# A change to a kernel

A Trainium2 kernel in raw Bass. Each change is traced through the code before it is run; then its result is given, and at the end why.

## The inputs

From the reference program:

~~~python
D_MODEL = 1024
BATCH = 1
SEQ = 128
DEPTH = 2
DEC_BATCH = 1
DEC_SEQ = 1024
PAST_LEN = 128
GRID_W = 64
HEAD_DIM = 64
ROPE_PAIRS = HEAD_DIM // 4
ROPE_THETA = 10000.0
Q_BLOCK = 128
EPS = 1e-6
DA_HEADS = 4
DA_VDIM = 2 * HEAD_DIM
DA_QK_W = DA_HEADS * 2 * HEAD_DIM
DA_W = DA_HEADS * DA_VDIM
ML_HEADS = 4
ML_DIM = 128
ML_W = ML_HEADS * ML_DIM
ML_CHUNK = 128
N_GATES = 2 * 2 * ML_HEADS
EVEN_WIDTHS = (DA_QK_W, DA_QK_W, DA_W, ML_W, ML_W, ML_W, ML_W, N_GATES)
EVEN_IN = 2 * DA_QK_W + DA_W + 4 * ML_W + N_GATES
MIX_W = DA_W + ML_W
GQA_Q_HEADS = 16
GQA_KV_HEADS = 4
GQA_GROUP = GQA_Q_HEADS // GQA_KV_HEADS
ODD_WIDTHS = (GQA_Q_HEADS * HEAD_DIM, GQA_KV_HEADS * HEAD_DIM, GQA_KV_HEADS * HEAD_DIM)
ODD_IN = (GQA_Q_HEADS + 2 * GQA_KV_HEADS) * HEAD_DIM
D_FF = -(-8 * D_MODEL // (3 * 256)) * 256
N_EVEN = (DEPTH + 1) // 2
N_ODD = DEPTH // 2
F32 = jnp.float32
kernel_name = 'hybrid_flow_diffattn_mlstm_gqa_step'
~~~

The reference program's inputs, by name, type and shape:

~~~text
x_prompt: float32 [1, 128, 1024]
x_sample: float32 [1, 1024, 1024]
c: float32 [1, 1024]
cache_da_k: float32 [1, 1, 128, 4, 2, 64]
cache_da_v: float32 [1, 1, 128, 4, 128]
state_mlstm_C: float32 [1, 1, 2, 4, 128, 128]
state_mlstm_n: float32 [1, 1, 2, 4, 128]
state_mlstm_m: float32 [1, 1, 2, 4]
cache_gqa_k: float32 [1, 1, 128, 4, 64]
cache_gqa_v: float32 [1, 1, 128, 4, 64]
c_ctx: float32 [1024]
norm1: float32 [2, 1024]
norm2: float32 [2, 1024]
w_mod: float32 [2, 1024, 6144]
b_mod: float32 [2, 6144]
w_in_even: float32 [1, 1024, 3600]
b_gate_even: float32 [1, 2, 2, 4]
qk_gain_even: float32 [1, 2, 2, 64]
lam_even: float32 [1, 4, 64]
da_norm_even: float32 [1, 128]
ml_norm_even: float32 [1, 128]
w_out_even: float32 [1, 1024, 1024]
w_in_odd: float32 [1, 1024, 1536]
qk_gain_odd: float32 [1, 2, 64]
w_out_odd: float32 [1, 1024, 1024]
w_ffn_in: float32 [2, 1024, 5632]
w_ffn_out: float32 [2, 2816, 1024]
~~~

## The kernel

This version passes the check below. Parts that the changes do not touch are left out, as marked.

~~~python
from contextlib import ExitStack
import numpy as np
import concourse.bass as bass
from concourse import mybir
F32 = mybir.dt.float32
F32R = mybir.dt.float32r
ACT = mybir.ActivationFunctionType
ALU = mybir.AluOpType
AX = mybir.AxisListType
P = 128
D = 1024
KB = D // P
NT = 9
# ... lines 14 to 19 left out
UNITS = 6
# ... lines 21 to 26 stand in the diff
ML_D = 128
# ... lines 28 to 30 left out
_SIZES = [("ident", P), ("mask_fwd", P), ("mask_bwd", P), ("cos", NL * 32), ("sin", NL * 32),
# ... lines 32 to 40 left out
class Link:
    def __init__(self, eng, sem, base=0):
        self.eng, self.sem, self.base, self.n = eng, sem, base, 0
# ... lines 44 to 47 left out
class Program:
    def __init__(self, nc, t):
        self.nc, self.t = nc, t
        self.stack = ExitStack()
        self.sems, self.counting, self.cleared = [], [], []
        self.n_buf = 0
    def sem(self, name):
        if self.cleared:
            handle = self.cleared.pop()
        else:
            handle = self.stack.enter_context(self.nc.semaphore(name + f"_{len(self.sems)}"))
            self.sems.append(handle)
        self.counting.append(handle)
        return handle
    def clear_semaphores(self):
        handles = self.counting
        self.counting = []
        self.cleared += handles
        with self.nc.Block() as block:
            @block.sync
            def _(sync):
                for h in handles[0::4]:
                    sync.sem_clear(h)
            @block.scalar
            def _(act):
                for h in handles[1::4]:
                    act.sem_clear(h)
            @block.vector
            def _(dve):
                for h in handles[2::4]:
                    dve.sem_clear(h)
            @block.gpsimd
            def _(pool):
                for h in handles[3::4]:
                    pool.sem_clear(h)
    def sb(self, stack, name, shape, dt=F32):
        self.n_buf += 1
        return stack.enter_context(self.nc.sbuf_tensor(f"{name}_{self.n_buf}", shape, dt))
    def ps(self, stack, name, shape):
        self.n_buf += 1
        return stack.enter_context(self.nc.psum_tensor(f"{name}_{self.n_buf}", shape, F32))
# ... lines 89 to 91 left out
    def load_parameters(self):
        nc = self.nc
        loaded, own, silu = self.sem("par_loaded"), self.sem("par_vector"), self.sem("par_scalar")
        lam = self.par("lam").rearrange("p (a b) -> p a b", a=4)
        with ExitStack() as s:
# ... lines 97 to 99 left out
            with nc.Block() as block:
# ... lines 101 to 104 left out
                def _(act):
# ... lines 106 to 108 left out
                    nc.scalar.activation(exps[:], dots[:], ACT.Exp).then_inc(silu, 1)
                @block.vector
                def _(dve):
                    link = Link(dve, own)
                    dve.wait_ge(loaded, 16)
                    link(nc.vector.tensor_tensor(prod[:], lam[:, 0:4:2, :], lam[:, 1:4:2, :], ALU.mult))
                    link(nc.vector.tensor_reduce(dots[:], prod[:], AX.X, ALU.add))
                    dve.wait_ge(silu, 2)
                    link(nc.vector.memset(self.map_weight[:, 0:1], 1.0))
                    link(nc.vector.tensor_tensor(self.map_weight[:, 1:2], exps[:, 1:2], exps[:, 0:1], ALU.subtract))
                    link(nc.vector.tensor_scalar(self.map_weight[:, 1:2], self.map_weight[:, 1:2], -LAM_INIT, None, ALU.add))
                    link(nc.vector.tensor_scalar(self.par("da_norm"), self.par("da_norm"), 1.0 - LAM_INIT, None, ALU.mult))
                @block.gpsimd
                def _(pool):
# ... lines 123 to 135 stand in the diff
                n = i - self.first
                if n >= self.slots:
# ... lines 138 to 163 stand in the diff
        return nc.vector.scalar_tensor_tensor(out=self.norm_scale[layer][which][:], in0=self.mod[layer][:, 24 * which + 8:24 * which + 16, :],
                                              scalar=1.0, in1=gain[:, :, None].broadcast_to([P, KB, 2]), op0=ALU.add, op1=ALU.mult)
    class Ahead:
        def __init__(self, program, stack, name, pieces, width, sources):
            self.raw = program.sb(stack, name, [P, pieces, width])
            self.loaded = [program.sem(f"{name}_loaded{i}") for i in range(pieces)]
            self.sources = sources
# ... lines 171 to 177 stand in the diff
        first = layer == 0 and which == 0
        keep = layer == 1 and which == 0
        groups = [(0, 1), (1, 4), (5, 4)]
        items = [(t0, n, k) for t0, n in groups for k in range(KB)]
        loaded = [self.sem(f"x_loaded{t}") for t in range(NT)] if first else []
        stored = self.sem("x_stored")
        squared, rms, normed, turned = (self.sem(f"norm_{x}") for x in ("squared", "rms", "normed", "turned"))
        scaled, split, rpow, gate_turned, gate_read = (self.sem(f"norm_{x}") for x in ("scaled", "split", "pow", "gate_turned", "gate_read"))
        x = self.x
        NB, NH = 4, 3
        mod_own = self.sem("norm_mod_own")
        with ExitStack() as s:
            xn = self.sb(s, "x_normed", [P, NT, D])
            ss = self.sb(s, "x_squares", [P, NT])
            rstd = self.sb(s, "x_rstd", [P, NT])
            h = self.sb(s, "h_scaled", [P, NH, 512])
# ... lines 194 to 201 stand in the diff
                    if first:
                        for t in range(NT):
                            sync.dma_start(x[:, t], self.t["x"][:, t]).then_inc(loaded[t], 16)
                        pieces.load(sync, MOD_FIRST)
                    if ahead is not None:
                        ahead.start(sync)
                    if keep:
                        sync.dma_start(self.t["x_kept"], x[:]).then_inc(stored, 16)
                        sync.wait_ge(stored, 16)
                @block.scalar
                def _(act):
                    def squares(group):
                        t0, cnt = group
                        for t in range(t0, t0 + cnt):
                            if first:
                                act.wait_ge(loaded[t], 16)
                            nc.scalar.activation(xn[:, t], x[:, t], ACT.Square, accum_out=ss[:, t:t + 1]).then_inc(squared, 1)
                    def scale_and_shift(which_group):
                        for n in range(which_group * KB, (which_group + 1) * KB):
                            t0, cnt, k = items[n]
                            act.wait_ge(turned, n + 1)
                            if n >= NH:
                                act.wait_ge(split, 2 * (n - NH + 1))
                            c = 0 if t0 == 0 else 1
                            nc.scalar.activation(h[:, n % NH, 0:cnt * P], bank[:, n % NB, 0:cnt * P], ACT.Identity,
                                                 scale=scale[:, k, c:c + 1], bias=shift[:, k, c:c + 1]).then_inc(scaled, 1)
                    squares(groups[0])
# ... lines 229 to 234 stand in the diff
                        squares(groups[2])
# ... lines 236 to 243 left out
                def _(dve):
                    def normalise(i):
                        t0, cnt = groups[i]
                        dve.wait_ge(squared, t0 + cnt)
                        nc.vector.tensor_scalar(ss[:, t0:t0 + cnt], ss[:, t0:t0 + cnt], 1.0 / D, EPS, ALU.mult, ALU.add).then_inc(rms, 1)
# ... lines 249 to 251 left out
                    def split_parts(which_group):
                        for n in range(which_group * KB, (which_group + 1) * KB):
# ... lines 254 to 256 left out
                            nc.vector.tensor_copy(hi, h[:, n % NH, 0:cnt * P]).then_inc(split, 1)
                            dve.wait_ge(split, 2 * n + 1)
                            nc.vector.tensor_tensor(self.lo[k // 4][:, k % 4, t0 * P:(t0 + cnt) * P], h[:, n % NH, 0:cnt * P],
                                                    hi.bitcast(F32), ALU.subtract).then_inc(split, 1)
                    if gate_out is not None:
                        for n in range(4):
                            dve.wait_ge(gate_turned, n + 1)
                            nc.vector.tensor_copy(gate_out[:, n // 2, 512 * (n % 2):512 * (n % 2) + 512], gbank[:, n]).then_inc(gate_read, 1)
                    normalise(0)
# ... lines 266 to 273 stand in the diff
                    if not first:
# ... lines 275 to 278 left out
                def _(pe):
                    for n in range(4 if gate_out is not None else 0):
                        for j in range(4):
                            k = 4 * (n % 2) + j
# ... lines 283 to 289 stand in the diff
                        if n >= NB:
                            pe.wait_ge(scaled, n - NB + 1)
                        for j in range(cnt):
                            mm = nc.tensor.transpose(bank[:, n % NB, j * P:(j + 1) * P],
                                                     xn[:, t0 + j, k * P:(k + 1) * P], self.ident)
                        mm.then_inc(turned, 1)
    def gate_rows(self, layer, which, out, ahead):
        nc = self.nc
        gate = self.mod[layer][:, 24 * which + 16:24 * which + 24, :]
        turned, read, read_odd = self.sem("gate_turned"), self.sem("gate_read"), self.sem("gate_read_odd")
# ... lines 300 to 323 left out
    def project(self, weights, chunks, out=None, residual=None, normed=(), ahead=None):
        nc = self.nc
        RAW = 2 if residual is None else 1
# ... lines 327 to 329 left out
        OB = NT if out is not None else 2
        squared, summed, powed, scaled, gained, roped, own = (self.sem("qk_" + x) for x in
            ("squared", "summed", "pow", "scaled", "gained", "roped", "vector"))
        stored = [self.sem(f"tile_stored{i}") for i in range(OB)]
# ... lines 334 to 345 left out
        with ExitStack() as s:
            raw = self.sb(s, "w_raw", [P, RAW, 4 * 512]) if ahead is None else ahead.raw
# ... lines 348 to 350 left out
            if normed:
# ... lines 352 to 354 left out
                total = self.sb(s, "qk_sums", [P, 8])
# ... lines 356 to 358 left out
            with nc.Block() as block:
                @block.sync
                def _(sync):
# ... lines 362 to 365 left out
                    if residual is not None:
                        src = self.t["x"] if residual["first"] else self.t["x_kept"]
# ... lines 368 to 471 left out
                def _(dve):
# ... lines 473 to 511 left out
                    def body(c, parity, again):
# ... lines 513 to 524 left out
                        for t in range(NT):
# ... lines 526 to 528 left out
                            else:
                                cols = slice(c * 512, (c + 1) * 512)
                                slot = (c * NT + t) % OB
# ... lines 532 to 543 left out
        loaded, raw = ahead.loaded, ahead.raw
# ... lines 545 to 548 left out
        stored = self.sem("y_stored")
# ... lines 550 to 590 left out
                        def turn(j):
                            u, nxt = TURN[j]
                            if nxt:
                                act.wait_ge(up_sum if u % 2 else gate_sum, g * 2 + u // 2 + 1)
                            elif not first:
                                act.wait_ge(y_sum, g * 18)
                            make(g * (UNITS // RAW) + (4 + j) // RAW + 1, (4 + j) % RAW, u)
# ... lines 598 to 710 left out
        RING = 4
# ... lines 712 to 801 left out
            def __init__(self, t, h, ctx):
                self.t, self.h, self.ctx = t, h, ctx
                self.groups, self.blocks = (1, 1) if ctx else (3, 3)
                self.chunks, self.width = (1, P) if ctx else (3, CW)
                self.n = t * M + h
                self.s = self.n * 2 if ctx else (t - 1) * (6 * M) + (2 * M + 6 * h)
                self.bank = (2 * h if ctx else 6 * h) % 4
                self.tr = self.n if ctx else (t - 1) * (3 * M) + (M + 3 * h)
                self.ring = h if ctx else M + 3 * h
                self.slot = h % 2
# ... lines 812 to 865 left out
                    def load(t, h):
                        heads = src[0, t] if isinstance(t, int) else src[0, bass.ds(t, 1)].rearrange("a p x -> p (a x)")
                        heads = heads[:, P * h:P * h + P].rearrange("p (m d) -> p m d", d=HD)
                        for j in range(2):
                            sync.dma_start(qd[:, h, :, j], heads).then_inc(q_loaded[h], 16)
# ... lines 871 to 936 left out
                    def turn(v, i):
                        if v is None or i >= v.groups:
                            return
                        if i == 0:
                            pe.wait_ge(mixed, v.n + 1)
                        if not (v.ctx and v.h < 2):
                            pe.wait_ge(pt_lo, v.tr + (i - 1))
                        for b in range(v.blocks):
                            k = i * v.blocks + b
                            mm = nc.tensor.transpose(tbank[:, (v.ring + i) % 2, b * P:(b + 1) * P],
                                                     first_map[:, v.slot, k * P:(k + 1) * P], self.ident)
                        mm.then_inc(pt_turned, 1)
# ... lines 949 to 1114 left out
    def grouped_queries(self, src, keys, values):
# ... lines 1116 to 1126 left out
            def __init__(self, t, g, ctx):
                self.t, self.g, self.ctx = t, g, ctx
                self.blocks = 1 if ctx else NB
                self.chunks, self.width = (1, P) if ctx else (3, CW)
                self.n = t * M + g
                self.heads = self.n * M
                self.s = self.n * M if ctx else (t - 1) * (3 * M * M) + (M * M + 3 * M * g)
                self.tr = self.n if ctx else (t - 1) * (M * NB) + (M + NB * g)
                self.ring = g if ctx else M + NB * g
                self.sums = self.n * M if ctx else (t - 1) * (3 * M * M) + (M * M + 3 * M * g)
                self.slot = g % 2
# ... lines 1138 to 1162 left out
        with ExitStack() as s2:
# ... lines 1164 to 1180 left out
            with nc.Block() as block:
                @block.sync
                def _(sync):
                    def load(t, g):
                        heads = src[g // 2, t] if isinstance(t, int) else src[g // 2, bass.ds(t, 1)].rearrange("a p x -> p (a x)")
                        heads = heads[:, 256 * (g % 2):256 * (g % 2) + 256].rearrange("p (h d) -> p h d", d=HD)
                        for j in range(2):
                            sync.dma_start(qd[:, g, :, j], heads).then_inc(q_loaded[g], 16)
# ... lines 1189 to 1195 left out
                def _(pool):
# ... lines 1197 to 1211 left out
                    def split_output(w):
                        pool.wait_ge(o_read, w.n + 1)
                        cols = slice(w.t * P, (w.t + 1) * P) if isinstance(w.t, int) else bass.ds(w.t * P, P)
                        half, mine = w.g // 2, slice(2 * w.g % 4, 2 * w.g % 4 + 2)
# ... lines 1216 to 1226 left out
                def _(pe):
# ... lines 1228 to 1250 left out
                    def turn(v, i, nxt):
                        if v is None or i >= v.blocks:
                            return
                        if i == 0:
                            pe.wait_ge(scaled, v.heads + M)
                            if nxt is not None:
                                pe.wait_ge(q_lo, nxt.n + 1)
                        bank_free(v, i)
                        for m in range(M):
                            mm = nc.tensor.transpose(tbank[:, (v.ring + i) % 3, m * P:(m + 1) * P],
                                                     probs[:, v.slot, m, i * P:(i + 1) * P], self.ident)
                        mm.then_inc(pt_turned, 1)
# ... lines 1263 to 1317 left out
                def _(act):
# ... lines 1319 to 1321 left out
                    def exps(x, m, w):
                        act.wait_ge(m_done, x.heads + m + 1)
                        for c in range(x.chunks):
                            if m == 0 and w is not None:
                                act.wait_ge(pt_turned, w.tr + (1 if w.ctx else 3 * c + 3))
                            nc.scalar.activation(probs[:, x.slot, m, c * x.width:(c + 1) * x.width],
                                                 sbank[:, (m * x.chunks + c) % 4, 0:x.width], ACT.Exp,
                                                 bias=nb[:, m % 2:m % 2 + 1], scale=-1.0,
# ... lines 1330 to 1367 left out
                def _(dve):
# ... lines 1369 to 1396 left out
                    def take_output(w):
# ... lines 1398 to 1401 left out
                        nc.vector.tensor_tensor(oT[HD:P], obank[0:HD, 1:M:2], low_part[:, 1:M:2], ALU.add).then_inc(o_read, 1)
                    def step(x, v, w, nxt):
# ... lines 1404 to 1415 left out
                            take_output(w)
# ... lines 1417 to 1429 stand in the diff
            wg_lo = self.sb(s, "gate_weights_lo", [P, KB * P], F32R)
# ... lines 1431 to 1436 left out
            mp = self.sb(s, "m_before", [R, NT])
# ... lines 1438 to 1444 stand in the diff
                    link = Link(dve, own)
# ... lines 1446 to 1452 left out
                    bias = self.par("b_gate")
# ... lines 1454 to 1487 left out
                    for t in range(NT):
                        dve.wait_ge(cols_turned, t + 1)
                        src = cb[:, t % 2, 0:NQ * R].rearrange("p (q r) -> p q r", q=NQ)
                        nc.vector.tensor_copy(self.gate_cols[:, t, :, 0, :], src[:, :, 0:4])
                        nc.vector.tensor_copy(self.gate_cols[:, t, :, 1, :], src[:, :, 32:36]).then_inc(cols_read, 1)
                @block.scalar
                def _(act):
                    act.wait_ge(loaded, 16)
                    nc.scalar.activation(wg_hi[:], wg[:], ACT.Copy).then_inc(w_hi, 1)
                    act.wait_ge(own, self.n_abs)
# ... lines 1498 to 1505 stand in the diff
                    pool.memset(m[:], 0.0)
                    pool.memset(row[:], 0.0).then_inc(row_zero, 1)
# ... lines 1508 to 1514 stand in the diff
                    sync.wait_ge(stored, 32)
                @block.tensor
                def _(pe):
                    pe.wait_ge(w_lo, 1)
                    for k in range(KB):
                        wh, wl = wg_hi[:, k * P:(k + 1) * P], wg_lo[:, k * P:(k + 1) * P]
                        for w, tokens in ((wh, self.hi), (wh, self.lo), (wl, self.hi)):
                            for n in range(3):
# ... lines 1523 to 1529 stand in the diff
                            pe.wait_ge(cols_read, t - 1)
# ... lines 1531 to 1537 stand in the diff
        s = ExitStack()
        kk = self.sb(s, "ml_k", [P, NT, H * W])
        vv = self.sb(s, "ml_v", [P, NT, H, AUG])
        qT = self.sb(s, "ml_qT", [P, NT, H * P])
# ... lines 1542 to 1549 stand in the diff
        with ExitStack() as s2:
            q = self.sb(s2, "ml_q", [P, 2, H * W])
            kT = self.sb(s2, "ml_kT", [P, 2, H * P])
            qb = self.ps(s2, "ml_q_bank", [P, 2, 512])
            kb = self.ps(s2, "ml_k_bank", [P, 2, 512])
            sb_ = self.ps(s2, "ml_s_bank", [P, 2, 512])
            with nc.Block() as block:
                @block.sync
                def _(sync):
                    for t in range(NT):
                        if t >= 2:
                            sync.wait_ge(turned, t - 1)
                        sync.dma_start(q[:, t % 2], src[3, t]).then_inc(q_loaded[t % 2], 16)
                        sync.dma_start(kk[:, t], src[4, t]).then_inc(q_loaded[t % 2], 16)
# ... lines 1564 to 1570 stand in the diff
                    pool.memset(vv[:, :, :, W:AUG], 1.0)
# ... lines 1572 to 1576 left out
                def _(pe):
# ... lines 1578 to 1586 left out
                    for t in range(NT):
# ... lines 1588 to 1591 left out
                        for h in range(H):
                            cols = slice(h * P, (h + 1) * P)
                            nc.tensor.transpose(qb[:, t % 2, cols], q[:, t % 2, cols], self.ident)
                            mm = nc.tensor.transpose(kb[:, t % 2, cols], kk[:, t, cols], self.ident)
# ... lines 1596 to 1609 stand in the diff
                        dve.wait_ge(turned, t + 1)
# ... lines 1611 to 1623 left out
        with ExitStack() as s2:
# ... lines 1625 to 1638 left out
            halves = lambda x: x.rearrange("p (a b) e -> p a b e", a=2)
# ... lines 1640 to 1644 left out
            def over_turns(body):
                for i, turn in enumerate(turns):
                    body(turn, turns[i + 1] if i + 1 < 2 * NT else None, turns[i - 1] if i > 0 else None)
            with nc.Block() as block:
                @block.sync
                def _(sync):
                    sync.wait_ge(state_done, 2)
# ... lines 1652 to 1658 stand in the diff
                        if not first:
# ... lines 1660 to 1675 left out
                    def add(n, d, tile, first):
# ... lines 1677 to 1693 left out
                def _(pe):
# ... lines 1695 to 1701 left out
                    def body(turn, nxt, last):
# ... lines 1703 to 1705 left out
                        if not first:
# ... lines 1707 to 1711 left out
                                                      start=True, stop=True)
# ... lines 1713 to 1719 stand in the diff
                            mm = nc.tensor.matmul(ab[:, h // 2, h % 2, 0:AUG], pt[:, d, h * P:(h + 1) * P], v(h), start=True, stop=True)
# ... lines 1721 to 1723 left out
                            pe.wait_ge(state_done, n)
# ... lines 1725 to 1731 stand in the diff
                def _(act):
                    def weights(n, d, tile, first):
                        act.wait_ge(arg_done, n + 1)
                        for h in range(H):
                            cols = slice(h * P, (h + 1) * P)
                            nc.scalar.activation(wt[:, d, cols], arg[:, d, cols], ACT.Exp, bias=col[:, d, A, h:h + 1]).then_inc(w_done, 1)
# ... lines 1738 to 1743 stand in the diff
                def _(dve):
                    def weight_arg(n, d, tile, first):
                        mask = self.par("mask_fwd" if d == 0 else "mask_bwd")
                        dve.wait_ge(r_turned, n + 1)
                        nc.vector.scalar_tensor_tensor(out=arg[:, d].rearrange("p (h t) -> p h t", h=H), in0=rb[:].rearrange("p (h t) -> p h t", h=H),
                                                       scalar=-1.0, in1=mask[:, None, :].broadcast_to([P, H, P]),
                                                       op0=ALU.mult, op1=ALU.add).then_inc(arg_done, 1)
# ... lines 1751 to 1753 left out
                    def body(turn, nxt, last):
# ... lines 1755 to 1774 left out
                        nc.vector.tensor_tensor(hn[:, d], num[:, :, 0:W], den[:, 2, :, None].broadcast_to([P, H, W]), ALU.mult).then_inc(h_turn, 1)
                        dve.wait_ge(upd_done, n + 1)
                        upd = ub[:, :, :, 0:AUG]
                        if first:
                            nc.vector.tensor_copy(halves(CT[:, d]), upd).then_inc(state_done, 1)
                        else:
                            dve.wait_ge(pool_state, n - 1)
                            nc.vector.tensor_tensor(halves(CT[:, d]), halves(CT[:, d]), upd, ALU.add).then_inc(state_done, 1)
                    weight_arg(*turn_of(0, 0))
# ... lines 1784 to 1790 stand in the diff
        with ExitStack() as s2:
# ... lines 1792 to 1797 stand in the diff
                    for t in range(NT):
# ... lines 1799 to 1806 stand in the diff
                        mine = slice(t * H, (t + 1) * H)
# ... lines 1808 to 1811 left out
                        pool.tensor_tensor(gate, gate, self.par("ml_norm")[:, None, :].broadcast_to([P, H, W]), ALU.mult).then_inc(gained, 1)
                @block.scalar
                def _(act):
                    for t in range(NT):
                        nc.scalar.activation(ST[:, t], hs[:, t].rearrange("p h w -> p (h w)"), ACT.Square).then_inc(squared, 1)
                    for t in range(NT):
                        act.wait_ge(o_loaded[t % RING], 16 * (t // RING + 1))
                        nc.scalar.activation(og[:, t % RING], og[:, t % RING], ACT.Sigmoid).then_inc(sig, 1)
                        if t > 0:
# ... lines 1821 to 1826 stand in the diff
                @block.vector
                def _(dve):
                    link = Link(dve, own)
                    def mean_squares(t):
# ... lines 1831 to 1833 left out
                        nc.vector.tensor_scalar(st[:, 1, mine], st[:, 0, mine], 1.0 / W, EPS, ALU.mult, ALU.add).then_inc(summed, 1)
# ... lines 1835 to 1840 left out
                    for t in range(NT):
# ... lines 1842 to 1845 left out
                        link(nc.vector.tensor_tensor(hs[:, t], hs[:, t], r[:, :, None].broadcast_to([P, H, W]), ALU.mult))
                        dve.wait_ge(gained, t + 1)
                        nc.vector.tensor_tensor(hs[:, t].rearrange("p h w -> p (h w)"), hs[:, t].rearrange("p h w -> p (h w)"), og[:, t % RING],
                                                ALU.mult).then_inc(ready, 1)
# ... lines 1850 to 1858 stand in the diff
                    dve.wait_ge(mod_own, 5)
                @block.tensor
                def _(pe):
                    for t in range(NT):
                        pe.wait_ge(ready, t + 1)
                        if t >= 2:
                            pe.wait_ge(lo_done, t - 1)
# ... lines 1866 to 1874 stand in the diff
        self.params = self.sb(s, "params", [P, N_PAR])
        self.ident = self.par("ident")
        self.silu_cond = self.sb(s, "silu_cond", [P, 2 * KB])
# ... lines 1878 to 1880 left out
        self.mod = [self.sb(s, f"mod{i}", [P, 48, 2]) for i in range(2)]
        self.norm_scale = [[self.sb(s, f"norm_scale{i}{j}", [P, KB, 2]) for j in range(2)] for i in range(2)]
        self.hi, self.lo = [None, None], [None, None]
        with s:
# ... lines 1885 to 1891 stand in the diff
                    with ExitStack() as s3:
# ... lines 1893 to 1907 stand in the diff
                self.clear_semaphores()
                self.norm(1, 0)
            gain = self.par("gain_odd")
            self.project(t["w_in_odd"], 3, out=t["mixer_in"],
# ... lines 1912 to 1919 left out
    def half_layer(self, layer, w_out, first):
        with ExitStack() as s:
            gate = self.sb(s, "gate_tokens", [P, 2, D])
            ahead = self.Ahead(self, s, "w_raw", 1, 4 * 512, [w_out[0, 0]])
            self.gate_rows(layer, 0, gate, ahead)
            self.project(w_out, 2, residual=dict(gate=gate, first=first), ahead=ahead)
        with ExitStack() as s:
            gate = self.sb(s, "gate_tokens", [P, 2, D])
            ahead = self.Ahead(self, s, "ff_raw", 2, D, [self.t["w_ffn"][layer, 0, u] for u in range(2)])
            self.norm(layer, 1, gate_out=gate, ahead=ahead)
            self.feed_forward(layer, gate, ahead)
_IN = ["par", "x", "w_mod", "w_in_even", "w_gates", "w_out_even", "w_in_odd", "w_out_odd", "w_ffn",
# ... lines 1932 to 1938 stand in the diff
    f = lambda x: np.ascontiguousarray(x, dtype=np.float32)
    cols = {}
    n = np.arange(P)
    cols["ident"] = np.eye(P)
# ... lines 1943 to 1967 left out
    def halves(w):
# ... lines 1969 to 2008 left out
~~~

## The check

Each version is built for the chip and then run in the instruction-level simulator with its race detector on. The run must end, and the outputs must be finite and agree with the reference within bounds. A version can fail by a data race, a semaphore race, a deadlock, NaN or inf, wrong values, a read of memory that it has not written, or a refusal by the build. The simulator fills memory that was never written with NaN and refuses most reads of bytes that still belong to an earlier tile. The race detector takes semaphore waits and drains, with what follows from them, as order. Queue order serves between TensorE's matmuls and transposes, except in the row-tile case below; on another engine it does not order a compute instruction's write after an earlier compute instruction's read, whatever the distance. It also counts as data races, when nothing orders them, two engines on one PSUM bank and 32-partition quadrant, reads included; two matmuls from different row tiles of one tiling mode into one bank and quadrant; and two Pool instructions in which different Q7 cores both read or both write the same 16 partitions, the cores being counted from each operand's start partition. A wait on an engine's compute instruction covers its earlier compute instructions. Most reads of SBUF or PSUM bytes last written under another tensor's name are refused, padding included.

## Change 1, to the kernel above

~~~diff
--- before.py
+++ after.py
@@ -21,6 +21,7 @@
 N_MOD = 6 * D
 MOD_PIECES = N_MOD // 256
 MOD_FIRST = 8
+MOD_GATES = 12
 EPS = 1e-6
 LAM_INIT = 0.2
 ML_H = 4
@@ -123,13 +124,18 @@
                     pool.memset(self.minus_half[:], -0.5)
                     pool.memset(self.minus_one[:], -1.0)
     class ModulationPieces:
-        def __init__(self, program, stack, name, slots, first, end):
-            self.program, self.slots, self.first, self.end = program, slots, first, end
+        def __init__(self, program, stack, name, slots, first, end, rows, sums=None):
+            self.program, self.slots, self.first, self.end, self.rows, self.sums = program, slots, first, end, rows, sums
+            self.banks = len(rows)
             self.raw = program.sb(stack, name, [P, slots, 2048])
+            self.row = program.sb(stack, name + "_row", [2, 2, 256])
             self.loaded = [program.sem(f"{name}_loaded{i}") for i in range(slots)]
-            self.used = program.sem(f"{name}_used")
-            self.n_loads = self.n_used = first
-            self.half = 0
+            self.used, self.row_read = program.sem(name + "_used"), program.sem(name + "_row_read")
+            self.turned = program.sem(name + "_turned") if sums is not None else None
+            self.stored = program.sem(name + "_stored") if sums is None else None
+            self.n_loads = first
+            self.n_steps = self.n_copies = 0
+            self.total = end - first
         def load(self, sync, end):
             w = self.program.t["w_mod"]
             for i in range(self.n_loads, min(end, self.end)):
@@ -138,26 +144,52 @@
                     sync.wait_ge(self.used, n - self.slots + 1)
                 sync.dma_start(self.raw[:, n % self.slots], w[i // MOD_PIECES, i % MOD_PIECES]).then_inc(self.loaded[n % self.slots], 16)
             self.n_loads = max(self.n_loads, min(end, self.end))
-        def multiply(self, pe, acc, blocks):
+        def turn(self, pe, n):
+            nc = self.program.nc
+            pe.wait_ge(self.row_read, n + 1)
+            for b in range(2):
+                mm = nc.tensor.matmul(self.sums[:, 2 * n + b], self.row[:, n % 2, b * P:(b + 1) * P], self.program.ident[0:2, 0:2],
+                                      start=True, stop=True)
+            mm.then_inc(self.turned, 1)
+        def multiply(self, pe, halves):
             nc = self.program.nc
             silu = self.program.silu_cond[:].rearrange("p (c k) -> p k c", c=2)
-            for _ in range(blocks):
-                i, b = self.n_used, self.half
-                n = i - self.first
-                if b == 0:
-                    pe.wait_ge(self.loaded[n % self.slots], 16 * (n // self.slots + 1))
-                out = acc[:, i // MOD_PIECES, 2 * (i % MOD_PIECES) + b]
-                for k in range(KB):
-                    at = k * 256 + b * P
-                    mm = nc.tensor.matmul(out, self.raw[:, n % self.slots, at:at + P], silu[:, k], start=(k == 0), stop=(k == KB - 1))
-                if b == 1:
+            for _ in range(min(halves, 2 * self.total - self.n_steps)):
+                n, half = self.n_steps // 2, self.n_steps % 2
+                slot = n % self.slots
+                if half == 0:
+                    pe.wait_ge(self.loaded[slot], 16 * (n // self.slots + 1))
+                    if n >= self.banks:
+                        pe.wait_ge(self.row_read, n - self.banks + 1)
+                for k in range(4 * half, 4 * half + 4):
+                    mm = nc.tensor.matmul(self.rows[n % self.banks][0:2, 0:256], silu[:, k], self.raw[:, slot, k * 256:(k + 1) * 256],
+                                          start=(k == 0), stop=(k == KB - 1))
+                if half == 1:
                     mm.then_inc(self.used, 1)
-                    self.n_used += 1
-                self.half = 1 - b
-    def finish_modulation(self, acc, layer, a, b):
+                    if self.sums is not None and n > 0:
+                        self.turn(pe, n - 1)
+                    if self.sums is not None and n == self.total - 1:
+                        self.turn(pe, n)
+                self.n_steps += 1
+        def copy_rows(self, act, pieces):
+            nc = self.program.nc
+            for _ in range(min(pieces, self.total - self.n_copies)):
+                n = self.n_copies
+                act.wait_ge(self.used, n + 1)
+                if n >= 2 and self.sums is not None:
+                    act.wait_ge(self.turned, n - 1)
+                if n >= 2 and self.sums is None:
+                    act.wait_ge(self.stored, 16 * (n - 1))
+                nc.scalar.activation(self.row[:, n % 2], self.rows[n % self.banks][0:2, 0:256], ACT.Copy).then_inc(self.row_read, 1)
+                if self.sums is None:
+                    act.wait_ge(self.row_read, n + 1)
+                    i = self.first + n
+                    nc.scalar.dma_start(self.program.t["mod_rows"][:, 2 * i * P:2 * (i + 1) * P], self.row[:, n % 2]).then_inc(self.stored, 16)
+                self.n_copies += 1
+    def finish_modulation(self, layer, a, b, sums):
         nc = self.nc
         bias = self.par("b_mod")[:, layer * 48 + a:layer * 48 + b]
-        return nc.vector.tensor_tensor(self.mod[layer][:, a:b], acc[:, layer, a:b], bias[:, :, None].broadcast_to([P, b - a, 2]), ALU.add)
+        return nc.vector.tensor_tensor(self.mod[layer][:, a:b], sums, bias[:, :, None].broadcast_to([P, b - a, 2]), ALU.add)
     def norm_scales(self, layer, which):
         nc = self.nc
         gain = self.par(("norm1", "norm2")[which])[:, layer * KB:(layer + 1) * KB]
@@ -171,7 +203,7 @@
         def start(self, sync):
             for i, source in enumerate(self.sources):
                 sync.dma_start(self.raw[:, i], source).then_inc(self.loaded[i], 16)
-    def norm(self, layer, which, gate_out=None, ahead=None, mod_sums=None):
+    def norm(self, layer, which, gate_out=None, ahead=None):
         nc = self.nc
         scale, shift = self.norm_scale[layer][which], self.mod[layer][:, 24 * which:24 * which + 8, :]
         gate = self.mod[layer][:, 24 * which + 16:24 * which + 24, :]
@@ -194,8 +226,9 @@
             bank = self.ps(s, "x_turned", [P, NB, 512])
             gbank = self.ps(s, "gate_turned", [P, 4, 512]) if gate_out is not None else None
             if first:
-                acc = mod_sums
-                pieces = self.ModulationPieces(self, s, "mod_raw", 3, 0, MOD_FIRST)
+                row_banks = self.ps(s, "mod_row_banks", [P, 2, 512])
+                sums = self.ps(s, "mod_sums", [P, 2 * MOD_FIRST, 2])
+                pieces = self.ModulationPieces(self, s, "mod_raw", 3, 0, MOD_FIRST, [row_banks[:, 0], row_banks[:, 1]], sums)
             with nc.Block() as block:
                 @block.sync
                 def _(sync):
@@ -229,6 +262,7 @@
                     squares(groups[1])
                     if first:
                         squares(groups[2])
+                        pieces.copy_rows(act, MOD_FIRST)
                         act.wait_ge(mod_own, 2)
                     scale_and_shift(0)
                     if not first:
@@ -266,8 +300,8 @@
                     normalise(1)
                     if first:
                         normalise(2)
-                        dve.wait_ge(pieces.used, MOD_FIRST)
-                        self.finish_modulation(acc, 0, 0, 2 * MOD_FIRST).then_inc(mod_own, 1)
+                        dve.wait_ge(pieces.turned, MOD_FIRST)
+                        self.finish_modulation(0, 0, 2 * MOD_FIRST, sums[:]).then_inc(mod_own, 1)
                         dve.wait_ge(mod_own, 1)
                         self.norm_scales(0, 0).then_inc(mod_own, 1)
                     split_parts(0)
@@ -283,7 +317,7 @@
                             mm = nc.tensor.transpose(gbank[:, n, j * P:(j + 1) * P], gate[:, k, n // 2:n // 2 + 1].to_broadcast([P, P]), self.ident)
                         mm.then_inc(gate_turned, 1)
                     if first:
-                        pieces.multiply(pe, acc, 2 * MOD_FIRST)
+                        pieces.multiply(pe, 2 * MOD_FIRST)
                     for n, (t0, cnt, k) in enumerate(items):
                         if k == 0:
                             pe.wait_ge(normed, t0 + cnt)
@@ -1417,13 +1451,14 @@
                         probs_lo(v, 3)
                     queries_lo(Unit(0, 0, True), None)
                     over_steps(dve, step)
-    def mlstm_gates(self, acc):
+    def mlstm_gates(self):
         nc = self.nc
         R = 36
         loaded, w_hi, w_lo, product, own, act_own, cols_turned, cols_read, stored, row_zero = (
             self.sem("mg_" + x) for x in ("loaded", "w_hi", "w_lo", "product", "vector", "scalar", "cols_turned", "cols_read", "stored", "row_zero"))
         TC = TOK // 3
         NQ = 6
+        GATE_ROWS = 7
         with ExitStack() as s:
             wg = self.sb(s, "gate_weights", [P, KB * P])
             wg_hi = self.sb(s, "gate_weights_hi", [P, KB * P], F32R)
@@ -1438,7 +1473,7 @@
             row = self.sb(s, "gate_rows", [R, NQ, TOK])
             gb = self.ps(s, "gate_banks", [P, 3, 512])
             cb = self.ps(s, "col_bank", [P, 2, 512])
-            pieces = self.ModulationPieces(self, s, "mod_raw_gates", 4, MOD_FIRST, MOD_FIRST + 12)
+            pieces = self.ModulationPieces(self, s, "mod_raw_gates", 4, MOD_FIRST, MOD_FIRST + MOD_GATES, [self.mod_row_bank])
             with nc.Block() as block:
                 @block.vector
                 def _(dve):
@@ -1498,8 +1533,11 @@
                     nc.scalar.activation(ef[:], ef[:], ACT.Exp).then_inc(act_own, 1)
                     act.wait_ge(act_own, 1)
                     nc.scalar.activation(ef[:], ef[:], ACT.Ln, bias=1.0).then_inc(act_own, 1)
+                    pieces.copy_rows(act, GATE_ROWS)
                     act.wait_ge(own, self.n_rows)
                     nc.scalar.activation(row[:, 2:NQ], row[:, 2:NQ], ACT.Exp).then_inc(act_own, 1)
+                    pieces.copy_rows(act, MOD_GATES)
+                    act.wait_ge(pieces.stored, 16 * MOD_GATES)
                 @block.gpsimd
                 def _(pool):
                     pool.memset(bsum[:], 0.0)
@@ -1508,7 +1546,7 @@
                 @block.sync
                 def _(sync):
                     sync.dma_start(wg[:], self.t["w_gates"]).then_inc(loaded, 16)
-                    pieces.load(sync, MOD_FIRST + 12)
+                    pieces.load(sync, MOD_FIRST + MOD_GATES)
                     sync.wait_ge(own, self.n_rows)
                     sync.dma_start(self.t["new_m"][0:4, :], m[0:4, P - 1:P]).then_inc(stored, 16)
                     sync.dma_start(self.t["new_m"][4:8, :], m[32:36, 0:1]).then_inc(stored, 16)
@@ -1523,7 +1561,7 @@
                                 mm = nc.tensor.matmul(gb[:, n, 0:TC], w, tokens[k // 4][:, k % 4, n * TC:(n + 1) * TC],
                                                       start=(k == 0 and w is wh and tokens is self.hi), stop=(k == KB - 1 and w is wl))
                     mm.then_inc(product, 1)
-                    pieces.multiply(pe, acc, 24)
+                    pieces.multiply(pe, 2 * MOD_GATES)
                     pe.wait_ge(act_own, 3)
                     for t in range(NT):
                         if t >= 2:
@@ -1531,7 +1569,7 @@
                         for i in range(NQ):
                             mm = nc.tensor.transpose(cb[:, t % 2, i * R:(i + 1) * R], row[:, i, t * P:(t + 1) * P], self.ident[0:R, 0:R])
                         mm.then_inc(cols_turned, 1)
-    def mlstm(self, src, acc):
+    def mlstm(self, src):
         nc = self.nc
         H, W = ML_H, ML_D
         A, RR, WI, EM, WS, DEC = range(6)
@@ -1542,8 +1580,8 @@
         ST = self.sb(s, "ml_scores", [P, NT, H * P])
         hs = self.sb(s, "ml_h", [P, NT, H, W])
         CT = self.sb(s, "ml_state", [P, 2, H, AUG])
-        A0, A1, A2, A3 = MOD_FIRST + 12, MOD_FIRST + 15, MOD_FIRST + 33, 2 * MOD_PIECES
-        pieces = self.ModulationPieces(self, s, "mod_raw_scan", 4, A0, A3)
+        A0, A1 = MOD_FIRST + MOD_GATES, 2 * MOD_PIECES
+        pieces = self.ModulationPieces(self, s, "mod_raw_scan", 4, A0, A1, [self.mod_row_bank])
         q_loaded = [self.sem(f"mq_loaded{i}") for i in range(2)]
         v_loaded, k_scaled = self.sem("mv_loaded"), self.sem("mk_scaled")
         turned, q_read, k_read, scored, s_read = (self.sem("mq_" + x) for x in ("turned", "q_read", "k_read", "scored", "s_read"))
@@ -1564,7 +1602,7 @@
                         sync.dma_start(vv[:, t, :, 0:W], src[5, t].rearrange("p (h e) -> p h e", h=H)).then_inc(v_loaded, 16)
                         if t == 2:
                             pieces.load(sync, A0 + 4)
-                    pieces.load(sync, A0 + 7)
+                    pieces.load(sync, A0 + 9)
                     sync.wait_ge(v_loaded, 16 * NT)
                 @block.gpsimd
                 def _(pool):
@@ -1596,14 +1634,16 @@
                         mm.then_inc(turned, 1)
                         if t > 0:
                             scores(t - 1)
-                        if t > 2:
-                            pieces.multiply(pe, acc, 1)
+                        if t > 3:
+                            pieces.multiply(pe, 2)
                     scores(NT - 1)
                 @block.scalar
                 def _(act):
                     for t in range(NT):
                         act.wait_ge(turned, t + 1)
                         nc.scalar.activation(qT[:, t], qb[:, t % 2], ACT.Copy).then_inc(q_read, 1)
+                        if t > 3:
+                            pieces.copy_rows(act, 1)
                 @block.vector
                 def _(dve):
                     for t in range(NT):
@@ -1652,7 +1692,7 @@
                     sync.dma_start(self.t["new_state"], CT[:]).then_inc(state_out, 16)
                     sync.wait_ge(state_out, 16)
                     sync.dma_start(CT[:], self.t["state"]).then_inc(state_in, 16)
-                    pieces.load(sync, A2 + 4)
+                    pieces.load(sync, A1)
                 @block.gpsimd
                 def _(pool):
                     def stage(n, d, tile, first):
@@ -1713,7 +1753,7 @@
                             mm.then_inc(inter_done, 1)
                         if nxt is not None:
                             turn_r(*nxt)
-                        pieces.multiply(pe, acc, 1)
+                        pieces.multiply(pe, 3 if n < 2 else 1)
                         v = lambda h: vv[:, bass.ds(tile, 1), h, :].rearrange("p a e -> p (a e)")
                         pe.wait_ge(pt_done, n + 1)
                         for h in range(H):
@@ -1725,7 +1765,7 @@
                         for h in range(H):
                             mm = nc.tensor.matmul(ub[:, h // 2, h % 2, 0:AUG], kw[:, d, h * P:(h + 1) * P], v(h), start=True, stop=True)
                         mm.then_inc(upd_done, 1)
-                        pieces.multiply(pe, acc, 1)
+                        pieces.multiply(pe, 1)
                     turn_r(*turn_of(0, 0))
                     over_turns(body)
                 @block.scalar
@@ -1738,6 +1778,7 @@
                     def body(turn, nxt, last):
                         if nxt is not None:
                             weights(*nxt)
+                        pieces.copy_rows(act, 2 if turn[0] < 2 else 1)
                     weights(*turn_of(0, 0))
                     over_turns(body)
                 @block.vector
@@ -1784,7 +1825,8 @@
                     weighted_scores(*turn_of(0, 0))
                     over_turns(body)
         RING = 4
-        mod_own = self.sem("mo_mod")
+        REST = 2 * (A1 - MOD_FIRST)
+        mod_own, rest_loaded, rest_turned = (self.sem("mo_mod_" + x) for x in ("vector", "loaded", "turned"))
         o_loaded = [self.sem(f"mo_loaded{i}") for i in range(RING)]
         own, squared, summed, powed, sig, gained, ready, turned, hi_done, lo_done = (self.sem("mo_" + x) for x in
             ("vector", "squared", "summed", "pow", "sigmoid", "gained", "ready", "turned", "hi", "lo"))
@@ -1792,6 +1834,8 @@
             og = self.sb(s2, "ml_gate", [P, RING, H * W])
             st = self.sb(s2, "ml_stats", [P, 3, NT * H])
             bank = self.ps(s2, "ml_turned", [P, 2, 512])
+            mod_rest = self.sb(s2, "mod_rest", [REST, 2, P])
+            rest = self.ps(s2, "mod_rest_turned", [P, 2, REST])
             with nc.Block() as block:
                 @block.sync
                 def _(sync):
@@ -1799,8 +1843,9 @@
                         if t >= RING:
                             sync.wait_ge(ready, t - RING + 1)
                         sync.dma_start(og[:, t % RING], src[6, t]).then_inc(o_loaded[t % RING], 16)
-                        if t == RING - 1:
-                            pieces.load(sync, A3)
+                        if t == RING:
+                            sync.wait_ge(pieces.stored, 16 * (A1 - A0))
+                            sync.dma_start(mod_rest[:], self.t["mod_rows"].rearrange("c (b x) -> b c x", x=P)[2 * MOD_FIRST:2 * A1]).then_inc(rest_loaded, 16)
                 @block.gpsimd
                 def _(pool):
                     for t in range(NT):
@@ -1821,6 +1866,8 @@
                             act.wait_ge(turned, t)
                             nc.scalar.activation(self.hi[1][:, :, (t - 1) * P:t * P], bank[:, (t - 1) % 2].rearrange("p (a b) -> p a b", a=4),
                                                  ACT.Copy).then_inc(hi_done, 1)
+                        if t < 3:
+                            pieces.copy_rows(act, 1)
                     act.wait_ge(turned, NT)
                     nc.scalar.activation(self.hi[1][:, :, (NT - 1) * P:NT * P], bank[:, (NT - 1) % 2].rearrange("p (a b) -> p a b", a=4),
                                          ACT.Copy).then_inc(hi_done, 1)
@@ -1850,9 +1897,11 @@
                         if t > 0:
                             low(t - 1)
                     low(NT - 1)
-                    dve.wait_ge(pieces.used, A3 - A0)
-                    self.finish_modulation(acc, 0, 2 * MOD_FIRST, 48).then_inc(mod_own, 1)
-                    self.finish_modulation(acc, 1, 0, 48).then_inc(mod_own, 1)
+                    dve.wait_ge(rest_turned, 1)
+                    split = 48 - 2 * MOD_FIRST
+                    sums = rest[:].rearrange("p c b -> p b c")
+                    self.finish_modulation(0, 2 * MOD_FIRST, 48, sums[:, 0:split]).then_inc(mod_own, 1)
+                    self.finish_modulation(1, 0, 48, sums[:, split:REST]).then_inc(mod_own, 1)
                     dve.wait_ge(mod_own, 2)
                     for layer, which in ((0, 1), (1, 0), (1, 1)):
                         self.norm_scales(layer, which).then_inc(mod_own, 1)
@@ -1866,9 +1915,13 @@
                         for h in range(H):
                             mm = nc.tensor.transpose(bank[:, t % 2, h * P:(h + 1) * P], hs[:, t, h], self.ident)
                         mm.then_inc(turned, 1)
-                        if pieces.n_used < A3:
-                            pieces.multiply(pe, acc, 2)
-                    pieces.multiply(pe, acc, 2 * (A3 - pieces.n_used))
+                        if t < 3:
+                            pieces.multiply(pe, 2)
+                        if t == RING + 2:
+                            pe.wait_ge(rest_loaded, 16)
+                            for c in range(2):
+                                mm = nc.tensor.transpose(rest[:, c, 0:REST], mod_rest[:, c], self.ident[0:REST, 0:REST])
+                            mm.then_inc(rest_turned, 1)
         s.close()
     def build(self):
         nc, s, t = self.nc, self.stack, self.t
@@ -1885,7 +1938,7 @@
             self.load_parameters()
             self.tokens(s, 1)
             with ExitStack() as s1:
-                mod_sums = self.ps(s1, "mod_sums", [P, 2, 48, 2])
+                self.mod_row_bank = self.ps(s1, "mod_row_bank", [P, 512])
                 self.gate_cols = self.sb(s1, "gate_cols", [P, NT, 6, 2, ML_H])
                 with ExitStack() as s2:
                     self.tokens(s2, 0)
@@ -1893,15 +1946,15 @@
                         ahead = self.Ahead(self, s3, "w_raw", 2, 4 * 512, [t["w_in_even"][0, h] for h in range(2)])
                         with ExitStack() as s4:
                             self.x = self.sb(s4, "x", [P, NT, D])
-                            self.norm(0, 0, ahead=ahead, mod_sums=mod_sums)
+                            self.norm(0, 0, ahead=ahead)
                         gain = self.par("gain_even")
                         self.project(t["w_in_even"], 7, out=t["mixer_in"], ahead=ahead,
                                      normed=[(8, gain[:, 0:2 * HD], 2 * HD), (8, gain[:, 2 * HD:4 * HD], 2 * HD)])
-                    self.mlstm_gates(mod_sums)
-                self.mlstm(t["mixer_in"], mod_sums)
+                    self.mlstm_gates()
+                self.mlstm(t["mixer_in"])
             self.tokens(s, 0)
+            self.clear_semaphores()
             self.attention(True, t["mixer_in"])
-            self.clear_semaphores()
             with ExitStack() as s1:
                 self.x = self.sb(s1, "x", [P, NT, D])
                 self.half_layer(0, t["w_out_even"], True)
@@ -1932,7 +1985,7 @@
        "cache_k_even", "cache_v_even", "cache_k_odd", "cache_v_odd", "state"]
 _OUT = [("y", (P, NT, D)), ("new_k_even", (P, 512)), ("new_v_even", (P, 512)), ("new_k_odd", (P, 256)),
         ("new_v_odd", (P, 256)), ("new_state", (P, 2, ML_H, AUG)), ("new_m", (8, 1))]
-_SCRATCH = [("mixer_in", (7, NT, P, 512)), ("x_kept", (P, NT, D))]
+_SCRATCH = [("mod_rows", (2, 2 * N_MOD)), ("mixer_in", (7, NT, P, 512)), ("x_kept", (P, NT, D))]
 def build_program(nc, tensors):
     Program(nc, tensors).build()
 def layout(i):
~~~

### Trace

1. The hunks, in order:
 - `MOD_GATES = 12` is new.
 - `ModulationPieces` gains row banks, `row` [2, 2, 256], and semaphores `row_read`, `turned` or `stored`, plus `turn`, a new `multiply` and `copy_rows`.
 - `finish_modulation` takes `sums` in place of `acc`.
 - `norm` allocates `row_banks`, `sums` [P, 16, 2] and passes them on. ACT copies 8 rows, DVE waits on `turned`, PE multiplies 16 halves.
 - `mlstm_gates` runs 12 pieces on `mod_row_bank`, with ACT copies 7 and then 5, and a wait on `stored`.
 - `mlstm` runs pieces 20..47 on the same bank. Multiplies and copies are spread over three blocks.
 - The output block gains `mod_rest` [80, 2, 128], `rest` [P, 2, 80], one load and two transposes.
 - `build` swaps `mod_sums` for `mod_row_bank` and moves `clear_semaphores` before attention.
 - DRAM scratch `mod_rows` (2, 12288) is added.

2. Shapes. `MOD_PIECES` = 6144/256 = 24, so there are 48 pieces: 0..7, 8..19, 20..47. The row matmul has lhsT `silu[:, k]` [128, 2] and rhs `raw[:, slot, k*256:(k+1)*256]` [128, 256], giving [2, 256], 1 KiB in one bank. The turn has lhsT [2, 128] and rhs ident [2, 2], giving [128, 2] in column block 2n+b. Both are legal: the operands are SBUF and the output PSUM. `mod_rows` viewed as 96 blocks of 128 and cut [16:96] gives 80 = `REST`. Split = 48 − 16 = 32 blocks go to layer 0 and 48 to layer 1. `finish_modulation` reads one PSUM tensor and one SBUF bias. All agree.

3. PSUM in the first `norm`: `x_turned` takes 4 banks, `mod_row_banks` 2, `mod_sums` 1 and the outer `mod_row_bank` 1. That makes 8 of 8 and fits. In `mlstm_gates` the printed total is 3+2+1. SBUF growth is 2 KiB for each `row` and 1 KiB for `mod_rest`; the full total cannot be formed.

4. Do the accumulation groups in one bank disturb each other? A piece uses `start=(k == 0)` over eight matmuls into its own bank. `turn` writes `sums`, another bank, with `start=True` and no later accumulation. `mod_row_bank` holds only one group, and piece n begins behind `pe.wait_ge(self.row_read, n - self.banks + 1)`. With banks = 1, n = 3 waits for 3 copies. ACT reads after `act.wait_ge(self.used, n + 1)`. No engine overlap occurs on that bank.

5. Norm path, `sums` given. n=0: multiply, used=1, ACT copies to row 0, row_read=1. n=1: multiply to bank 1, then turn(0) waits row_read 1. n=2: multiply waits row_read 1, and the copy waits `turned` 1 before overwriting row 0. n=7: multiply, turn(6), turn(7), turned=8. DVE waits 8. The increments come from one PE queue, which the Trainium skill's TensorE page says completes matmuls in order. This path closes, with no cycle: copy n needs turn(n−2), which needs only copy n−2 and multiply n−1.

6. Is there a cycle in `mlstm_gates`? ACT copies 7 rows, then waits `own`. PE can multiply piece 7 (row_read 7) and stalls at piece 8. Loading piece 11 needs used 8, which is reached. The column transposes come after the multiply on PE, and ACT's later `copy_rows(act, MOD_GATES)` yields the remaining 5. DVE's rows are computed before its printed `cols_turned` wait; the lines between are left out, but nothing printed makes them need a later PE step.

7. Now the other arm, `sums is None`, first used in the gates block. The lines are:
 `if n >= 2 and self.sums is None: act.wait_ge(self.stored, 16 * (n - 1))`
 the copy into `self.row[:, n % 2]`, then
 `act.wait_ge(self.row_read, n + 1)` and
 `nc.scalar.dma_start(... self.row[:, n % 2]).then_inc(self.stored, 16)`.
 There is one `stored` semaphore for both row slots. n=0: store 0 is issued from row 0 with no wait afterwards. n=1: no wait on `stored`; store 1 is issued from row 1. n=2: wait `stored` >= 16, then overwrite row 0.

8. Can that wait be met by something other than store 0? At n=2 both stores 0 and 1 have been issued. The waits between them, `used` and `row_read`, concern PE and the ACT copy, not store 0. So store 1 alone can raise `stored` to 16, or the two can fill it together. The Trainium skill's DMA page says completion is not FIFO per issuing engine, and that two DMAs in flight on one semaphore let the lower wait pass before the earlier transfer has landed.

9. How far does this go on the chip? The slowest non-unit dimension of the SBUF side is 2 partitions and of the DRAM side 2, so at most k = 2 engines carry a store. By that page the sequencer writes 16 − 2 = 14 at once for each. Two issued stores give 28 at once, above 16 before either need have landed. The copy for n=2 could then overwrite row 0 while store 0 still reads it, a data race as the consequence.

10. Does another wait repair the order? At n=3 the wait is 32 with stores 0, 1 and 2 issued; the same gap holds one store later. At n=11 the wait is 160 with 11 stores issued, 176 in all. Only the block's end, `act.wait_ge(pieces.stored, 16 * MOD_GATES)` = 192, is a full count, and it comes too late. The suspicion follows through: intermediate waits on a shared DMA semaphore. In contrast, `loaded[n % self.slots]` and `o_loaded[t % RING]` have one semaphore per slot.

11. The scan. First block: t = 4..8 gives 5 pieces and 5 copies; load n=8 needs used 5, reached. Loop: turns 0 and 1 do 3+1 halves, the other 16 do 1+1, so 4+16 = 20 pieces. ACT copies 2+2+16 = 20. Last block: t = 0, 1, 2 gives 3. The total is 28 = 48 − 20. At turn 0, the fourth half-piece onward waits on an ACT copy placed after `weights(*nxt)`, which needs `arg_done` 2. Where DVE issues `weight_arg` for the next turn is left out, so a cycle there cannot be shown either way. The `stored` pattern of step 7 recurs here.

12. The read of `mod_rows`: sync at t=4 waits `16 * (A1 - A0)` = 448, the full count of 28 stores. Gate stores were awaited in full. ACT reaches copies 25..27 at t = 0..2, whose `og` slots are loaded before sync's wait. PE at t=6 waits `rest_loaded` 16, and `mod_rest` is written whole. Two transposes into one bank, 640 bytes, precede DVE's `rest_turned` wait. This closes.

13. Moving `clear_semaphores` changes which handles are reused. Attention now takes cleared handles. Printed waits on the modulation stores are full before it, and the clear's block follows. How many handles attention adds is left out; no fault is shown.

14. Weighing: the arithmetic, banks and full-count waits hold. The one fault shown is the single `stored` semaphore with two row stores in flight, met at the third copy in `mlstm_gates`. The wait for 16 can be met by store 1's increments, on every run of that code as far as ordering goes. The overwrite of row 0 is its consequence, while the ambiguous wait itself comes first. The forecast is a semaphore race in the gates block, with a data race on `row` as the nearest alternative.

Verdict before the run: it fails with a semaphore race (chance of passing: 9 in 100).

### Result

The version failed with a semaphore race.

~~~text
SemaphoreRace: Activation (I-2841) waits for semaphore $170 mod_raw_gates_stored_70 >= 16, which can be met by Activation (I-2834) (incremented it to 16) and also by Activation (I-2838) (incremented it to 32): on hardware the wait may pass after either.
~~~

## Trying a fix

Steps 7 and 8 found it: `mod_raw_gates_stored_70` is the shared `stored`, I-2834 is store 0 (to 16), I-2838 store 1 (to 32), and I-2841 the third copy's wait. Each row slot needs its own semaphore and counts; the scan's pieces share the mended class.

~~~diff
--- before.py
+++ after.py
@@ -133,5 +133,5 @@
             self.used, self.row_read = program.sem(name + "_used"), program.sem(name + "_row_read")
             self.turned = program.sem(name + "_turned") if sums is not None else None
-            self.stored = program.sem(name + "_stored") if sums is None else None
+            self.stored = [program.sem(f"{name}_stored{i}") for i in range(2)] if sums is None else None
             self.n_loads = first
             self.n_steps = self.n_copies = 0
@@ -180,10 +180,10 @@
                     act.wait_ge(self.turned, n - 1)
                 if n >= 2 and self.sums is None:
-                    act.wait_ge(self.stored, 16 * (n - 1))
+                    act.wait_ge(self.stored[n % 2], 16 * (n // 2))
                 nc.scalar.activation(self.row[:, n % 2], self.rows[n % self.banks][0:2, 0:256], ACT.Copy).then_inc(self.row_read, 1)
                 if self.sums is None:
                     act.wait_ge(self.row_read, n + 1)
                     i = self.first + n
-                    nc.scalar.dma_start(self.program.t["mod_rows"][:, 2 * i * P:2 * (i + 1) * P], self.row[:, n % 2]).then_inc(self.stored, 16)
+                    nc.scalar.dma_start(self.program.t["mod_rows"][:, 2 * i * P:2 * (i + 1) * P], self.row[:, n % 2]).then_inc(self.stored[n % 2], 16)
                 self.n_copies += 1
     def finish_modulation(self, layer, a, b, sums):
@@ -1538,5 +1538,6 @@
                     nc.scalar.activation(row[:, 2:NQ], row[:, 2:NQ], ACT.Exp).then_inc(act_own, 1)
                     pieces.copy_rows(act, MOD_GATES)
-                    act.wait_ge(pieces.stored, 16 * MOD_GATES)
+                    for stored_row in pieces.stored:
+                        act.wait_ge(stored_row, 16 * (MOD_GATES // 2))
                 @block.gpsimd
                 def _(pool):
@@ -1845,5 +1846,6 @@
                         sync.dma_start(og[:, t % RING], src[6, t]).then_inc(o_loaded[t % RING], 16)
                         if t == RING:
-                            sync.wait_ge(pieces.stored, 16 * (A1 - A0))
+                            for stored_row in pieces.stored:
+                                sync.wait_ge(stored_row, 16 * ((A1 - A0) // 2))
                             sync.dma_start(mod_rest[:], self.t["mod_rows"].rearrange("c (b x) -> b c x", x=P)[2 * MOD_FIRST:2 * A1]).then_inc(rest_loaded, 16)
                 @block.gpsimd
~~~

Copy n waits for exactly the n // 2 stores already issued from its slot, and the next store on that semaphore follows the wait. The final counts are 96 each for 12 gate rows and 224 each for 28 scan rows. Two more semaphores are held before the clear; their total rests on left-out lines. The remaining risk is a hidden fault in the scan, likely small, since the printed piece and copy counts agree. Chance of passing: 83 in 100.

The patched version passed the check.

The run confirms that one `stored` semaphore per row slot, with counts split to match, satisfies the check; the patched version was not run on a chip. The patch cures the fault, keeps two stores in flight and gives up no part of the change, at the price of two more semaphores. The gates and the scan were mended together, so neither hunk was tested alone. That the semaphore total fits had rested on left-out lines.

## Why change 1 failed

Where DMAs share a completion semaphore, an increment outside a wait's count is safe only if it is ordered after the wait or after the increments counted; store 1 was neither. The Trainium skill's DMA page asks for one semaphore per in-flight slot. Before the change the sums stayed in PSUM, so no row store existed. A chip could be harmed: the third copy may overwrite row 0 while store 0 still reads it (not run).

The trace in hindsight. The forecast before the run was right, and steps 7 and 8 decided it. Step 11 is off by one where it says "the fourth half-piece onward": five rows are copied before the loop, so at turn 0 the third half-piece, which begins scan piece n=6 and waits for `row_read` 6, is the first to need a copy placed after `weights(*nxt)`. Step 9's k = 2 rests on the access patterns as printed; how the builder splits them is not shown. Steps 6, 11 and 13 leaned on left-out lines. The pass of the patched version shows that no deadlock or clear fault met that check, with the rest of the change unchanged.

To carry over. When a change adds DMAs that share a completion semaphore, check for each wait that every increment it does not count is ordered after the wait or after the increments it counts. One semaphore per buffer slot gives that, where the slot's next DMA is issued only after the wait for its earlier ones.
